# Debug dumps of the attention selection state: extent of the score dump and the point in the attention phase where the SP queue issues the dumps

A Trainium2 kernel in raw Bass, reviewed for correctness before it was run.

## The reference

~~~python
import jax, jax.numpy as jnp
from jax import lax
import numpy as np
D_MODEL = 1024
BATCH = 1
SEQ = 1024
DEPTH = 2
DEC_BATCH = 1
DEC_SEQ = 32
PAST_LEN = 512
CHUNK = 64
N_MIXERS = 2
N_ATT = (DEPTH + N_MIXERS - 1) // N_MIXERS
N_REC = DEPTH // N_MIXERS
EPS = 1e-6
N_HEADS = 8
ATT_WIDTH = D_MODEL
HEAD_DIM = ATT_WIDTH // N_HEADS
N_KV_HEADS = 2
GROUP = N_HEADS // N_KV_HEADS
KV_WIDTH = N_KV_HEADS * HEAD_DIM
IDX_HEADS = 8
IDX_DIM = 128
MAX_SELECT = 256
QBLK = 128
ROPE_THETA = 10000.0
ATT_SCALE = HEAD_DIM ** -0.5
IDX_SCALE = (IDX_HEADS * IDX_DIM) ** -0.5
ATT_IN = 2 * ATT_WIDTH + 2 * KV_WIDTH + IDX_HEADS * IDX_DIM + IDX_DIM + IDX_HEADS
REC_HEADS = 8
REC_DK = 128
REC_DV = D_MODEL // REC_HEADS
REC_KW = REC_HEADS * REC_DK
REC_WIDTH = REC_HEADS * REC_DV
REC_IN = 2 * REC_KW + 2 * REC_WIDTH
kernel_name = 'dsa_hgrn2_streaming_step'
def split_cols(p, sizes):
    out = []
    off = 0
    for s in sizes:
        out.append(p[..., off:off + s])
        off += s
    return out
def rmsnorm(x, w):
    xf = x.astype(jnp.float32)
    y = xf * lax.rsqrt(jnp.mean(xf * xf, axis=-1, keepdims=True) + EPS)
    return (y * w.astype(jnp.float32)).astype(x.dtype)
def rope(x, pos):
    half = x.shape[-1] // 2
    inv = ROPE_THETA ** (-jnp.arange(half, dtype=jnp.float32) / half)
    ang = pos.astype(jnp.float32)[:, None] * inv[None, :]
    cos = jnp.cos(ang)[None, :, None, :]
    sin = jnp.sin(ang)[None, :, None, :]
    xf = x.astype(jnp.float32)
    x1, x2 = xf[..., :half], xf[..., half:]
    return jnp.concatenate([x1 * cos - x2 * sin, x2 * cos + x1 * sin], axis=-1).astype(x.dtype)
def attn_project(hn, w_in, pos):
    B, L, _ = hn.shape
    p = hn @ w_in
    q, k, v, z, qi, ki, wi = split_cols(p, [ATT_WIDTH, KV_WIDTH, KV_WIDTH, ATT_WIDTH, IDX_HEADS * IDX_DIM, IDX_DIM, IDX_HEADS])
    q = rope(q.reshape(B, L, N_HEADS, HEAD_DIM), pos)
    k = rope(k.reshape(B, L, N_KV_HEADS, HEAD_DIM), pos)
    v = v.reshape(B, L, N_KV_HEADS, HEAD_DIM)
    qi = rope(qi.reshape(B, L, IDX_HEADS, IDX_DIM), pos)
    ki = rope(ki.reshape(B, L, 1, IDX_DIM), pos)[:, :, 0]
    return q, k, v, z, qi, ki, wi
def dsa_attend(q, qi, wi, q_pos, k, v, ki, k_pos, n_sel):
    B, T = q.shape[:2]
    f32 = jnp.float32
    idx_logits = jnp.einsum('bthd,bsd->bths', qi.astype(f32), ki.astype(f32))
    score = jnp.einsum('bth,bths->bts', wi.astype(f32) * IDX_SCALE, jax.nn.relu(idx_logits))
    q_chunk = q_pos // CHUNK
    admissible = (k_pos[None, :] // CHUNK) <= q_chunk[:, None]
    score = jnp.where(admissible[None], score, -jnp.inf)
    _, sel = lax.top_k(score, n_sel)
    valid = (k_pos[sel] // CHUNK) <= q_chunk[None, :, None]
    take = jax.vmap(lambda rows, ids: rows[ids])
    k_sel = take(k, sel)
    v_sel = take(v, sel)
    qg = q.reshape(B, T, N_KV_HEADS, GROUP, HEAD_DIM)
    logits = jnp.einsum('btkgd,btskd->btkgs', qg, k_sel).astype(f32) * ATT_SCALE
    logits = jnp.where(valid[:, :, None, None, :], logits, -jnp.inf)
    probs = jax.nn.softmax(logits, axis=-1).astype(v.dtype)
    o = jnp.einsum('btkgs,btskd->btkgd', probs, v_sel)
    return o.reshape(B, T, N_HEADS, HEAD_DIM)
def attn_out(o, z, w_out):
    B, L = o.shape[:2]
    return (o.reshape(B, L, ATT_WIDTH) * jax.nn.silu(z)) @ w_out
def attn_prompt(hn, w_in, w_out):
    B, L, _ = hn.shape
    pos = jnp.arange(L, dtype=jnp.int32)
    q, k, v, z, qi, ki, wi = attn_project(hn, w_in, pos)
    n_sel = min(MAX_SELECT, L // 4)
    def block(b):
        start = b * QBLK
        sl = lambda a: lax.dynamic_slice_in_dim(a, start, QBLK, axis=1)
        qpos = start + jnp.arange(QBLK, dtype=jnp.int32)
        return dsa_attend(sl(q), sl(qi), sl(wi), qpos, k, v, ki, pos, n_sel)
    o = lax.map(block, jnp.arange(L // QBLK, dtype=jnp.int32))
    o = jnp.moveaxis(o, 0, 1).reshape(B, L, N_HEADS, HEAD_DIM)
    return attn_out(o, z, w_out), k, v, ki
def attn_sample(hn, w_in, w_out, ck, cv, cki):
    B, T, _ = hn.shape
    past = ck.shape[1]
    pos = past + jnp.arange(T, dtype=jnp.int32)
    q, k, v, z, qi, ki, wi = attn_project(hn, w_in, pos)
    k_all = jnp.concatenate([ck.astype(k.dtype), k], axis=1)
    v_all = jnp.concatenate([cv.astype(v.dtype), v], axis=1)
    ki_all = jnp.concatenate([cki.astype(ki.dtype), ki], axis=1)
    k_pos = jnp.arange(past + T, dtype=jnp.int32)
    n_sel = min(MAX_SELECT, (past + T) // 4)
    o = dsa_attend(q, qi, wi, pos, k_all, v_all, ki_all, k_pos, n_sel)
    return attn_out(o, z, w_out), k, v, ki
def rec_project(hn, w_in, lb):
    B, L, _ = hn.shape
    p = hn @ w_in
    q, fp, vi, z = split_cols(p, [REC_KW, REC_KW, REC_WIDTH, REC_WIDTH])
    f = lb + (1.0 - lb) * jax.nn.sigmoid(fp.astype(jnp.float32))
    q = jax.nn.silu(q.astype(jnp.float32)).reshape(B, L, REC_HEADS, REC_DK)
    g = jnp.log(f).reshape(B, L, REC_HEADS, REC_DK)
    k = (1.0 - f).reshape(B, L, REC_HEADS, REC_DK)
    v = vi.astype(jnp.float32).reshape(B, L, REC_HEADS, REC_DV)
    return q, k, v, g, z
def rec_chunk(S0, q, k, v, g):
    C = q.shape[1]
    b = jnp.cumsum(g, axis=1)
    causal = jnp.tril(jnp.ones((C, C), dtype=bool))
    diff = jnp.minimum(b[:, :, None] - b[:, None, :], 0.0)
    decay = jnp.where(causal[None, :, :, None, None], jnp.exp(diff), 0.0)
    scores = jnp.einsum('bthk,bshk,btshk->bhts', q, k, decay)
    o = jnp.einsum('bhts,bshv->bthv', scores, v) + jnp.einsum('bthk,bhkv->bthv', q * jnp.exp(b), S0)
    b_last = b[:, -1]
    S = jnp.exp(b_last)[..., None] * S0 + jnp.einsum('bshk,bshv->bhkv', k * jnp.exp(b_last[:, None] - b), v)
    return o, S
def rec_out(o, z, gnorm, w_out, dtype):
    B, L = o.shape[:2]
    o = o * lax.rsqrt(jnp.mean(o * o, axis=-1, keepdims=True) + EPS) * gnorm.astype(jnp.float32)
    o = o.reshape(B, L, REC_WIDTH) * jax.nn.silu(z.astype(jnp.float32))
    return o.astype(dtype) @ w_out
def rec_prompt(hn, w_in, w_out, gnorm, lb):
    B, L, _ = hn.shape
    q, k, v, g, z = rec_project(hn, w_in, lb)
    S0 = jnp.zeros((B, REC_HEADS, REC_DK, REC_DV), jnp.float32)
    n = L // CHUNK
    to_chunks = lambda a: jnp.moveaxis(a.reshape((B, n, CHUNK) + a.shape[2:]), 1, 0)
    def step(S, xs):
        o, S = rec_chunk(S, *xs)
        return S, o
    S, o = lax.scan(step, S0, (to_chunks(q), to_chunks(k), to_chunks(v), to_chunks(g)))
    o = jnp.moveaxis(o, 0, 1).reshape(B, L, REC_HEADS, REC_DV)
    return rec_out(o, z, gnorm, w_out, hn.dtype), S.astype(hn.dtype)
def rec_sample(hn, w_in, w_out, gnorm, lb, S0):
    q, k, v, g, z = rec_project(hn, w_in, lb)
    o, S = rec_chunk(S0.astype(jnp.float32), q, k, v, g)
    return rec_out(o, z, gnorm, w_out, hn.dtype), S.astype(S0.dtype)
def setup_inputs(seed: int = 0) -> dict:
    key = jax.random.key(seed)
    ks = jax.random.split(key, 14)
    nrm = lambda kk, shape, scale: jax.random.normal(kk, shape, jnp.float32) * scale
    return {
        'x_prompt': nrm(ks[0], (BATCH, SEQ, D_MODEL), 1.0),
        'x_sample': nrm(ks[1], (DEC_BATCH, DEC_SEQ, D_MODEL), 1.0),
        'cache_k': nrm(ks[2], (N_ATT, DEC_BATCH, PAST_LEN, N_KV_HEADS, HEAD_DIM), 1.0),
        'cache_v': nrm(ks[3], (N_ATT, DEC_BATCH, PAST_LEN, N_KV_HEADS, HEAD_DIM), 1.0),
        'cache_kidx': nrm(ks[4], (N_ATT, DEC_BATCH, PAST_LEN, IDX_DIM), 1.0),
        'state_rec': nrm(ks[5], (N_REC, DEC_BATCH, REC_HEADS, REC_DK, REC_DV), 0.3),
        'norm_w': 1.0 + nrm(ks[6], (DEPTH, D_MODEL), 0.02),
        'final_norm_w': 1.0 + nrm(ks[7], (D_MODEL,), 0.02),
        'att_w_in': nrm(ks[8], (N_ATT, D_MODEL, ATT_IN), D_MODEL ** -0.5),
        'att_w_out': nrm(ks[9], (N_ATT, ATT_WIDTH, D_MODEL), ATT_WIDTH ** -0.5),
        'rec_w_in': nrm(ks[10], (N_REC, D_MODEL, REC_IN), D_MODEL ** -0.5),
        'rec_w_out': nrm(ks[11], (N_REC, REC_WIDTH, D_MODEL), REC_WIDTH ** -0.5),
        'rec_gnorm_w': 1.0 + nrm(ks[12], (N_REC, REC_HEADS, REC_DV), 0.02),
        'rec_lb_logits': nrm(ks[13], (N_REC, REC_KW), 0.5),
    }
def reference(x_prompt, x_sample, cache_k, cache_v, cache_kidx, state_rec, norm_w, final_norm_w,
              att_w_in, att_w_out, rec_w_in, rec_w_out, rec_gnorm_w, rec_lb_logits):
    p_lb = jax.nn.softmax(rec_lb_logits.astype(jnp.float32), axis=0)
    lb = jnp.cumsum(p_lb, axis=0) - p_lb[0]
    h = x_prompt
    kp, vp, kip, sp = [], [], [], []
    for i in range(DEPTH):
        j = i // N_MIXERS
        hn = rmsnorm(h, norm_w[i])
        if i % N_MIXERS == 0:
            out, k, v, ki = attn_prompt(hn, att_w_in[j], att_w_out[j])
            kp.append(k)
            vp.append(v)
            kip.append(ki)
        else:
            out, s = rec_prompt(hn, rec_w_in[j], rec_w_out[j], rec_gnorm_w[j], lb[j])
            sp.append(s)
        h = h + out
    y_prompt = rmsnorm(h, final_norm_w)
    h = x_sample
    ks_, vs_, kis_, ss_ = [], [], [], []
    for i in range(DEPTH):
        j = i // N_MIXERS
        hn = rmsnorm(h, norm_w[i])
        if i % N_MIXERS == 0:
            out, k, v, ki = attn_sample(hn, att_w_in[j], att_w_out[j], cache_k[j], cache_v[j], cache_kidx[j])
            ks_.append(k)
            vs_.append(v)
            kis_.append(ki)
        else:
            out, s = rec_sample(hn, rec_w_in[j], rec_w_out[j], rec_gnorm_w[j], lb[j], state_rec[j])
            ss_.append(s)
        h = h + out
    y_sample = rmsnorm(h, final_norm_w)
    k_prompt = jnp.stack(kp)
    v_prompt = jnp.stack(vp)
    kidx_prompt = jnp.stack(kip)
    state_rec_prompt = jnp.stack(sp)
    k_sample = jnp.stack(ks_)
    v_sample = jnp.stack(vs_)
    kidx_sample = jnp.stack(kis_)
    state_rec_sample = jnp.stack(ss_)
    return (y_prompt, y_sample, k_prompt, v_prompt, kidx_prompt, state_rec_prompt,
            k_sample, v_sample, kidx_sample, state_rec_sample)
_drawn_inputs = setup_inputs
def setup_inputs(seed=0):
    import zlib
    import numpy as np
    out = dict(_drawn_inputs(seed))
    spreads = {}
    factors = {'state_rec': 7.621, 'final_norm_w': 2.863, 'rec_gnorm_w': 5.538}
    for name, (base, spread) in spreads.items():
        noise = np.random.default_rng([zlib.crc32(name.encode()), seed]).standard_normal(out[name].shape)
        drawn = base * np.exp(spread * noise) if base else spread * noise
        out[name] = __import__('jax').numpy.asarray(drawn.astype(out[name].dtype))
    for name, factor in factors.items():
        out[name] = (out[name] * factor).astype(out[name].dtype)
    return out
~~~

## The kernel before

This version failed with a data race:

~~~text
RaceCondition: Single-core race (core 0)
WRITE(score_68) without proper synchronization with prior op READ(score_68) that updates v_stored to 48, but this WRITE only waited on v_stored >= 32. The prior op is SDMA packets on HWDGE queue of SP (qSPDynamicHW) engines 0,1,2,3,4,5,6,7,8,9,10,11,12,13,14,15 (#108 on engine 0).
Prior Instruction I-340 :  SP DMACopy wait:S[logits_ready]>=64 out=[dt.float32@dbg_set:[[4768, 128], [1, 4768]]] in=[dt.float32@score_68_set:[[4768, 128], [1, 4768]]] queue=qSPDynamicHW mode=Copy oob_is_err=True cce_op=AluOpType.bypass single_packet=False ant_dge_precooked=True  update:S[v_stored]+=16
Current Instruction I-14326 : DVE TensorScalarPtr out=[dt.float32@score_68_set+4224:[[4768, 32], [1, 544]]] in=[dt.float32@ranks_85_set:[[1024, 32], [1, 544]], 1000000000000000000000000000000] op0=AluOpType.mult reverse0=False op1=AluOpType.bypass reverse1=False apply_transpose=False is_tensor_scalar_addr=False is_scalar_tensor_tensor=False is_tensor_tensor_scan=False negate_second_output=False  update:S[mark_order]++1
~~~

Parts that the change does not touch are left out, as marked.

~~~python
from contextlib import ExitStack
import numpy as np
import concourse.bass as bass
from concourse import mybir
ALU = mybir.AluOpType
ACT = mybir.ActivationFunctionType
AX = mybir.AxisListType
F32 = mybir.dt.float32
F32R = mybir.dt.float32r
BF16 = mybir.dt.bfloat16
U32 = mybir.dt.uint32
U8 = mybir.dt.uint8
P = 128
D = 1024
KT = D // P
SEQ, DEC, PAST = 1024, 32, 512
T = SEQ + DEC
NT = (T + P - 1) // P
SAMPLE = NT - 1
CW = T // 3
EPS = 1e-6
HEADS, KVH, GROUP, HD = 8, 2, 4, 128
IH = 8
ATT_SCALE = HD ** -0.5
IDX_SCALE = (IH * 128) ** -0.5
SEL_PROMPT, SEL_SAMPLE = 256, (PAST + DEC) // 4
BLK = 64
KEYS_S = PAST + DEC
FAR = -3.0e38
OFF = 1.0e30
Q0, K0, V0, Z0, QI0, KI0, WI0 = 0, 1024, 1280, 1536, 2560, 3584, 3712
VW = KVH * HD + IH
W_SLOTS = 3
TILES = [KI0] + [QI0 + P * i for i in range(IH)] + [K0 + P * i for i in range(KVH)]
for _i in range(HEADS):
    TILES += [Q0 + P * _i, Z0 + P * _i]
RH, DK, DV = 8, 128, 128
REC_Q, REC_F, REC_V, REC_Z = range(4)
REC_TILES = [(_part, _head) for _head in range(RH) for _part in (REC_F, REC_Q, REC_V, REC_Z)]
REC_SLOTS = 3
LEVELS = 6
G_FLOOR = 1.0e-19
def rows(t):
    return DEC if t == SAMPLE else P
def span(t):
    return slice(t * P, t * P + rows(t))
def keys(t):
    return KEYS_S if t == SAMPLE else P * (t + 1)
class Space:
    def __init__(self, nc, start):
        self.nc, self.at = nc, start
    def __call__(self, name, shape, dt=F32):
        t = self.nc.alloc_sbuf_tensor_at(name, shape, dt, offset=self.at)
        size = (2 if dt == BF16 else 4) * int(np.prod(shape[1:]))
        self.at += (size + 31) // 32 * 32
        return t
BIG = KT * T * 4
def build(nc, io):
    with ExitStack() as ctx:
        def sem(name):
            return ctx.enter_context(nc.semaphore(name))
        ps = [ctx.enter_context(nc.psum_tensor(f"bank{i}", [P, 512], F32)) for i in range(4)]
        wide = ctx.enter_context(nc.psum_tensor("wide", [P, 4, 512], F32))
        space = Space(nc, (nc.sbuf_base + 31) // 32 * 32)
        ident = space("ident", [P, P])
        columns = space("columns", [P, 4, KT])
        half = space("minus_half", [P, 1])
        stats = space("stats", [P, 3, NT])
        hi_at, lo_at, third_at = (space.at + i * BIG for i in range(3))
        rest_at = space.at + 3 * BIG
        S = dict(io=io, sem=sem, ps=ps, wide=wide, ident=ident, columns=columns, half=half, stats=stats,
                 lo_at=lo_at, third_at=third_at, rest_at=rest_at)
        S["hn_hi"] = Space(nc, hi_at)("hn_hi", [P, KT, T], F32R)
        S["hn_lo"] = Space(nc, lo_at)("hn_lo", [P, KT, T], F32R)
        S["gT"] = Space(nc, third_at)("qiT_zT_gT", [P, KT, T])
        S["pT"] = Space(nc, hi_at)("pT", [P, 2, 8, GROUP, P])
        S["wf_raw"] = Space(nc, hi_at)("wf_raw", [P, KT, D])
        S["wf_lo"] = Space(nc, hi_at)("wf_lo", [P, KT, D], F32R)
        S["wf_hi"] = Space(nc, lo_at)("wf_hi", [P, KT, D], F32R)
        S["rw_raw"] = Space(nc, third_at)("rw_raw", [P, REC_SLOTS, KT, P])
        S["rw_lo"] = Space(nc, third_at)("rw_lo", [P, REC_SLOTS, KT, P], F32R)
        S["rw_hi"] = Space(nc, third_at + REC_SLOTS * KT * P * 4)("rw_hi", [P, REC_SLOTS, KT, P], F32R)
        S["rec_raw_in"] = [sem(f"rec_raw_in{i}") for i in range(REC_SLOTS)]
        S["rec_hi_done"], S["rec_lo_done"] = sem("rw_hi"), sem("rw_lo")
        S["dbg"] = nc.dram_tensor("dbg", (P, sum(keys(t) for t in range(2, NT))), F32, kind="Internal").ap()
        S["dbg2"] = nc.dram_tensor("dbg2", (P, 21), F32, kind="Internal").ap()
        S["dbg3"] = nc.dram_tensor("dbg3", (P, 35), F32, kind="Internal").ap()
        S["q_dram"] = nc.dram_tensor("q_rotated", (HEADS, HD, T), F32, kind="Internal").ap()
        S["h_dram"] = nc.dram_tensor("residual", (T, D), F32, kind="Internal").ap()
        S["g_dram"] = nc.dram_tensor("gated", (RH, DV, T), F32, kind="Internal").ap()
        space = Space(nc, rest_at)
        S["kT"] = space("kT", [P, KVH, T])
        S["kiT"] = space("kiT", [P, T])
        S["v"] = space("v", [P, NT, KVH * HD])
        S["kTs"] = space("kT_sample", [P, KVH, KEYS_S])
        S["cv"] = space("cache_v", [P, PAST // P, KVH * HD])
        S["score_at"] = space.at
        S["score"] = space("score", [P, sum(keys(t) for t in range(2, NT))])
        S["open"] = space("open_mask", [P, 3 * P])
        v_at = space.at - (3 * P + sum(keys(t) for t in range(2, NT)) - PAST // P * 384) * 4
        S["wv_raw"] = Space(nc, v_at)("wv_raw", [P, KT, VW])
        S["wv_lo"] = Space(nc, v_at)("wv_lo", [P, KT, VW], F32R)
        w_at = space.at
        S["w_raw"] = space("w_raw", [P, W_SLOTS, KT, P])
        S["w_lo"] = Space(nc, w_at)("w_lo", [P, W_SLOTS, KT, P], F32R)
        S["w_hi"] = space("w_hi", [P, W_SLOTS, KT, P], F32R)
        S["q_first"] = Space(nc, space.at)("q_first", [P, 2, HEADS, P])
        S["cos"] = space("cos", [P, T])
        S["sin"] = space("sin", [P, T])
        S["wo_at"] = w_at
        S["wo_raw"] = Space(nc, w_at)("wo_raw", [P, KT, D])
        S["wo_lo"] = Space(nc, w_at)("wo_lo", [P, KT, D], F32R)
        assert w_at + KT * D * 4 <= space.at
        ni = NT - 2
        S["counts"] = space("counts", [P, 2 * ni])
        S["limits"] = space("limits", [P, 3, ni])
        S["sel"] = space("select_state", [P, 5, ni])
        S["bits"] = space("bits", [P, 3, ni], U32)
        S["marks_at"] = space.at
        S["marks"] = space("marks", [P, 2, D], BF16)
        S["ranks"] = space("ranks", [P, D])
        S["wo_hi0_at"] = space.at
        parts = Space(nc, S["marks_at"])
        S["kiT_lo"], S["kiTs_hi"] = parts("kiT_lo", [P, T], F32R), parts("kiTs_hi", [P, KEYS_S], F32R)
        assert parts.at <= space.at
        S["wo_hi"] = [Space(nc, at)(f"wo_hi{n}", [P, KT, 512], F32R) for n, at in enumerate((space.at, rest_at))]
        S["wo_hi_done"], S["wo_lo_done"] = sem("wo_hi"), sem("wo_lo")
        S["raw_in"] = [sem(f"raw_in{i}") for i in range(W_SLOTS)]
        S["w_hi_done"], S["w_lo_done"] = sem("w_hi"), sem("w_lo")
        S["tables_in"], S["cache_in"] = sem("tables_in"), sem("cache_in")
        layers(nc, S, space)
def split_normed(dve, S, layer, bank, g, t, tr_ready, count, hi_done, lo_done, act_hi_done=None):
    r = rows(t)
    dve.wait_ge(tr_ready, count)
    x = bank.rearrange("p (k q) -> p k q", k=4)[:, :, 0:r]
    w = S["columns"][:, layer, 4 * g:4 * g + 4]
    hi = S["hn_hi"][:, 4 * g:4 * g + 4, span(t)]
    if act_hi_done:
        dve.wait_ge(act_hi_done, t + 1)
    else:
        own = count if layer else t + 1
        dve.tensor_tensor(hi, x, w.unsqueeze(2).to_broadcast([P, 4, r]), ALU.mult).then_inc(hi_done, 1)
        dve.wait_ge(hi_done, own)
    for k in range(4):
        last = dve.scalar_tensor_tensor(S["hn_lo"][:, 4 * g + k, span(t)], x[:, k], w[:, k:k + 1],
                                        hi[:, k].bitcast(F32), ALU.mult, ALU.subtract)
    last.then_inc(lo_done, 1)
def product(pe, out, left, right):
    passes = [(l, r) for k in range(KT) for l, r in ((left[0](k), right[0](k)), (left[0](k), right[1](k)),
                                                     (left[1](k), right[0](k)))]
    for n, (l, r) in enumerate(passes):
        last = pe.matmul(out, l, r, start=n == 0, stop=n == len(passes) - 1)
    return last
def out_weights_hi(act, S, c):
    (ks, cols), n = weight_pieces()[c], c // 2
    act.copy(S["wo_hi"][n][:, ks, :], S["wo_raw"][:, ks, cols]).then_inc(S["wo_hi_done"], 1)
def out_weights_lo(engine, S, c):
    (ks, cols), n = weight_pieces()[c], c // 2
    engine.wait_ge(S["wo_hi_done"], c + 1)
    engine.tensor_tensor(S["wo_lo"][:, ks, cols], S["wo_raw"][:, ks, cols], S["wo_hi"][n][:, ks, :].bitcast(F32),
                         ALU.subtract).then_inc(S["wo_lo_done"], 1)
def split_weights_hi(act, S, c):
    slot = c % W_SLOTS
    act.wait_ge(S["raw_in"][slot], 16 * (c // W_SLOTS + 1))
    act.copy(S["w_hi"][:, slot], S["w_raw"][:, slot]).then_inc(S["w_hi_done"], 1)
def split_weights_lo(pool, S, c):
    slot = c % W_SLOTS
    pool.wait_ge(S["w_hi_done"], c + 1)
    pool.tensor_tensor(S["w_lo"][:, slot], S["w_raw"][:, slot], S["w_hi"][:, slot].bitcast(F32),
                       ALU.subtract).then_inc(S["w_lo_done"], 1)
def token_block(t):
    return (slice(T - P, T), slice(P - DEC, P)) if t == SAMPLE else (span(t), slice(0, P))
def weight_pieces():
    return [(slice(4 * g, 4 * g + 4), slice(512 * n, 512 * (n + 1))) for n in range(2) for g in range(2)]
def output_product(pe, S, g_parts, w_parts, t, n, chunks):
    kinds = ((0, 0), (0, 1)) if t == SAMPLE else ((0, 0), (0, 1), (1, 0))
    for k in chunks:
        for x, y in kinds:
            last = pe.matmul(out_bank(S, t, n), g_parts[x][:, t % 2, k, :], w_parts[y][n][:, k, :],
                             start=k == 0 and (x, y) == kinds[0], stop=k == KT - 1 and (x, y) == kinds[-1])
    return last
def out_bank(S, t, n):
    return S["wide"][:, 2 + t, :] if t < 2 and n == 0 else S["ps"][(2 * t + n) % 4][:]
def norm_stats_pool(pool, stats, half, t, squares_ready, count, pool_order, rstd_ready):
    r = rows(t)
    pool.wait_ge(squares_ready, count)
    pool.tensor_scalar(stats[0:r, 1, t:t + 1], stats[0:r, 0, t:t + 1], 1.0 / D, EPS, ALU.mult,
                       ALU.add).then_inc(pool_order, 1)
    pool.wait_ge(pool_order, t + 1)
    pool.tensor_tensor(stats[0:r, 2, t:t + 1], stats[0:r, 1, t:t + 1], half[0:r, :],
                       ALU.pow).then_inc(rstd_ready, 1)
def token_rows(io, t):
    if t == SAMPLE:
        return io["x_sample"][0]
    return io["x_prompt"][0, span(t), :]
def cached_keys(score):
    return score[:, 0:PAST // P * 384].rearrange("p (b c) -> p b c", b=PAST // P)
def layers(nc, S, space):
    swapped = space("swapped", [P, 3, CW])
    relu = space("relu", [P, 2, 512])
# ... lines 201 to 229 left out
def input_norm(nc, S):
# ... lines 231 to 239 left out
    FIRST_WEIGHT = 3
# ... lines 241 to 248 left out
    KV = KVH * HD
    def sync(sp):
# ... lines 251 to 269 left out
        for name in ("cos", "sin", "limits"):
            sp.dma_start(S[name][:], io[name]).then_inc(S["tables_in"], 16)
        ck = cached_keys(S["score"])
        sp.dma_start(ck[:, :, 0:256], io["cache_k"][0, 0].rearrange("(b p) h d -> p b (h d)", p=P)).then_inc(S["cache_in"], 16)
        sp.dma_start(ck[:, :, 256:384], io["cache_kidx"][0, 0].rearrange("(b p) d -> p b d", p=P)).then_inc(S["cache_in"], 16)
# ... lines 275 to 386 left out
def attention_project(nc, S):
    io, sem, ps, wide, hn = S["io"], S["sem"], S["ps"], S["wide"], (S["hn_hi"], S["hn_lo"])
    zT, kT, kiT, v, ident, q_dram = S["gT"], S["kT"], S["kiT"], S["v"], S["ident"], S["q_dram"]
    kTs, cv, score, opened = S["kTs"], S["cv"], S["score"], S["open"]
    w_in = io["att_w_in"][0].rearrange("(k p) c -> p k c", p=P)
    qiT = zT[:, 0:2]
# ... lines 393 to 398 left out
    for t in itiles:
        at[t] = off
        off += keys(t)
    score_groups = [[(0, 2), (0, 3), (0, 4), (1, 4)], [(0, 5), (1, 5), (0, 6), (1, 6)],
                    [(0, 7), (1, 7), (0, SAMPLE), (1, SAMPLE)]]
    units, split_after = [], {}
    for c, col in enumerate(tiles):
        for part in range(3):
# ... lines 407 to 410 left out
            else:
# ... lines 412 to 415 left out
                if 2 <= c <= IH + 1:
                    units += [("score", c - 2, piece, t) for piece, t in score_groups[part]]
    N = len(units)
    dves = [u[0] == "rope" for u in units]
    n_act = list(range(N + 1))
    n_dve = [sum(dves[:i]) for i in range(N + 1)]
    n_rope = [sum(u[0] in ("rope", "q") for u in units[:i]) for i in range(N + 1)]
    n_q = [sum(u[0] == "q" for u in units[:i]) for i in range(N + 1)]
    n_score = [sum(u[0] == "score" for u in units[:i]) for i in range(N + 1)]
    last_of_tile = {u[1]: i for i, u in enumerate(units) if u[0] != "score"}
    after = {}
    for c in range(SLOTS, len(tiles)):
        projected = [i for i, u in enumerate(units) if u[0] != "score" and u[1] == c - SLOTS + 1]
        after.setdefault(projected[1], []).append(c)
    after_pool = {i + (units[i + 1][0] == "score"): cs for i, cs in after.items()}
    BITS, PACE = 31, 5000
    rope_last = max(i for i, u in enumerate(units) if u[0] == "rope")
# ... lines 433 to 449 left out
    KIS_AFTER = 5
# ... lines 451 to 461 left out
    k_tr, k_out, stored, open_done = sem("k_tr"), sem("k_out"), [sem("stored0"), sem("stored1")], sem("open_done")
    v_stored = sem("v_stored")
    raw, w_hi, w_lo = S["w_raw"], S["w_hi"], S["w_lo"]
    w = (w_hi, w_lo)
# ... lines 466 to 468 left out
    NI = len(itiles)
    SIGNED = (itiles.index(6), itiles.index(7))
    signs = S["signs"]
    k_rows = ranks[:, 0:768].rearrange("p (s c) -> p s c", s=2)
    ck = cached_keys(score)
    if True:
        def sync(sp):
# ... lines 476 to 495 left out
            for c in range(SLOTS, len(tiles) + SLOTS):
# ... lines 497 to 500 left out
                if c == SLOTS:
                    sp.wait_ge(v_read, NT)
                    sp.dma_start(io["v_prompt"][0, 0].rearrange("(t p) h d -> p t (h d)", p=P), v[:, 0:SAMPLE, :]).then_inc(v_stored, 16)
                    sp.dma_start(io["v_sample"][0, 0].rearrange("t h d -> t (h d)"), v[0:DEC, SAMPLE, :]).then_inc(v_stored, 16)
                for i in range(done, last_of_tile[c - SLOTS] + 1):
                    if i in rows_before:
# ... lines 507 to 510 left out
        def rows_stored(engine):
            engine.wait_ge(stored[0], 32 * ((NT + 1) // 2))
            engine.wait_ge(stored[1], 32 * (NT // 2))
        S["rows_stored"], S["v_stored"], S["open_done"], S["cache_out"] = rows_stored, v_stored, open_done, cache_out
        S["units_read"], S["ropes_read"], S["k_rows_out"] = (act_read, n_act[N]), (dve_read, n_dve[N]), k_out
        def tensor(pe):
# ... lines 517 to 534 left out
            for i, (kind, c, part, target) in enumerate(units):
# ... lines 536 to 544 left out
                bank = ps[i % 4]
                if kind != "score" and c > seen:
                    seen = c
                    pe.wait_ge(lo_done, seen + 1)
# ... lines 549 to 551 left out
                else:
                    t, n = target, keys(target)
                    size = n if n <= 512 else n // 2
                    if units[i - 1][0] != "score":
                        pe.wait_ge(idx_lo_done, 1 + 3 * (c + 1) + (2 if (part, t) == score_groups[0][0] else 3))
                    of_keys = [x[:, part * size:(part + 1) * size] for x in (kis if t == SAMPLE else ki)]
# ... lines 558 to 562 left out
        def scalar(act):
# ... lines 564 to 573 left out
            def count_signs(step):
                act.wait_ge(proposed, step + 1)
                for i in SIGNED:
                    t = itiles[i]
                    act.activation(signs[0:rows(t), 0:keys(t)], score[0:rows(t), at[t]:at[t] + keys(t)], ACT.Sign,
                                   bias=bits[0:rows(t), (step + 1) % 2, i:i + 1].bitcast(F32), scale=-1.0,
                                   accum_out=counts[0:rows(t), i:i + 1]).then_inc(act_counted, 1)
                    act.wait_ge(act_counted, len(SIGNED) * step + SIGNED.index(i) + 1)
            counted = 0
            for i, (kind, c, part, target) in enumerate(units):
# ... lines 584 to 602 left out
                else:
                    s, r, n = n_score[i], rows(target), keys(target)
                    size = n if n <= 512 else n // 2
                    if s >= 2:
# ... lines 607 to 663 left out
        def vector(dve):
# ... lines 665 to 672 left out
            def tile(i, t):
                return score[0:rows(t), at[t]:at[t] + keys(t)]
            def close(t):
                if t != SAMPLE:
                    step(dve.memset(score[0:BLK, at[t] + keys(t) - BLK:at[t] + keys(t)], FAR))
            def flat(j):
                return sel[:, j, :]
# ... lines 680 to 690 left out
            def turn():
# ... lines 692 to 695 left out
                for i, t in enumerate(itiles):
                    step(dve.tensor_scalar(sel[:, 3, i:i + 1], flat(2)[:, i:i + 1], -2.0 if i in SIGNED else -1.0,
                                           keys(t) + 1.0, ALU.mult, ALU.add))
                for i, t in enumerate(itiles):
                    r = rows(t)
# ... lines 701 to 705 left out
            def count(i, t, bound, op, first):
                r = rows(t)
                dve.wait_ge(order, n_order - (i > 0))
                step(dve.tensor_scalar(marks[0:r, i % 2, 0:keys(t)], tile(i, t), bound, 0.0, op, ALU.add,
                                       accum_out=counts[0:r, first + i:first + i + 1]))
            def search(n):
# ... lines 712 to 722 left out
                    if i not in SIGNED:
                        count(i, t, bits[0:rows(t), (n + 1) % 2, i:i + 1].bitcast(F32), ALU.is_lt, 0)
                decide()
            def next_float():
                found, up = bits[:, BITS % 2, :], bits[:, (BITS + 1) % 2, :]
                link(dve.tensor_scalar(up, found, 0x7F800000, None, ALU.bitwise_and))
                link(dve.tensor_scalar(up.bitcast(F32), up.bitcast(F32), 2.0 ** -23, None, ALU.mult))
                link(dve.tensor_tensor(up.bitcast(F32), found.bitcast(F32), up.bitcast(F32), ALU.add))
                link(dve.memset(counts[:, 0:NI], 0.0))
                for i in SIGNED:
                    t = itiles[i]
                    count(i, t, bits[0:rows(t), (BITS + 1) % 2, i:i + 1].bitcast(F32), ALU.is_ge, 0)
                dve.wait_ge(order, n_order)
                link(dve.tensor_tensor(bits[:, 2, :], counts[:, 0:NI], flat(2), ALU.is_ge))
                for i in range(NI):
                    if i not in SIGNED:
                        step(dve.memset(bits[:, 2, i:i + 1], 0))
                dve.wait_ge(order, n_order)
                link(dve.copy_predicated(found, bits[:, 2, :], up))
            dve.wait_ge(const_in, 48)
            work = [begin, turn]
            begun = False
            for i, (kind, c, part, target) in enumerate(units):
                if kind == "rope":
                    dve.wait_ge(act_read, n_act[i + 1])
                    dst = rotated(i)
                    dve.tensor_tensor(dst, ps[i % 4][:, 0:CW], cos[:, part * CW:(part + 1) * CW],
                                      ALU.mult).then_inc(dve_read, 1)
                elif kind == "score":
                    s, r, n, h = n_score[i], rows(target), keys(target), c
                    size = n if n <= 512 else n // 2
                    dst = score[0:r, at[target] + part * size:at[target] + (part + 1) * size]
                    if s == 0:
                        dve.wait_ge(v_read, NT)
                        dve.wait_ge(cache_tr, 3)
                    dve.wait_ge(act_read, n_act[i + 1])
                    if h == 0:
                        dve.tensor_scalar(dst, relu[0:r, s % 2, 0:size], wi[0:r, target, h:h + 1], None,
                                          ALU.mult).then_inc(scored, 1)
                    else:
                        dve.wait_ge(scored, s)
                        dve.scalar_tensor_tensor(dst, relu[0:r, s % 2, 0:size], wi[0:r, target, h:h + 1], dst,
                                                 ALU.mult, ALU.add).then_inc(scored, 1)
                if i in split_after:
                    rope = split_after[i]
                    hi, lo = halves(rope)
                    dve.wait_ge(idx_hi_done, split_count(rope))
                    dve.tensor_tensor(lo, rotated(rope), hi.bitcast(F32), ALU.subtract).then_inc(idx_lo_done, 1)
                if i == KIS_AFTER:
                    dve.wait_ge(idx_hi_done, kis_count)
                    dve.tensor_tensor(kis[1][:], kiTs[:], kis[0][:].bitcast(F32), ALU.subtract).then_inc(idx_lo_done, 1)
                if kind != "score" and n_score[i] == n_score[N]:
                    if not begun:
                        begun = True
                        dve.wait_ge(scored, n_score[i])
                    if kind == "rope" and work:
                        work.pop(0)()
            for n in range(BITS):
                search(n)
            next_float()
    return dict(sync=sync, tensor=tensor, scalar=scalar, gpsimd=gpsimd, vector=vector)
def attention(nc, S):
    sem, ps, wide, pT, q_dram = S["sem"], S["ps"], S["wide"], S["pT"], S["q_dram"]
    gT, kT, v, ident = S["gT"], S["kT"], S["v"], S["ident"]
    kTs, cv, score, opened = S["kTs"], S["cv"], S["score"], S["open"]
    items = [(t, h) for t in range(NT) for h in range(HEADS)]
    N, LAG, RING = len(items), 4, 5
    masks, off = {0: opened[:, 0:P], 1: opened[:, P:3 * P]}, 0
    for t in range(2, NT):
        masks[t] = score[0:rows(t), off:off + keys(t)]
        off += keys(t)
    def banks(i):
        n = (keys(items[i][0]) + P - 1) // P
        return [(a, min(4, n - a)) for a in range(0, n, 4)]
    first_bank = [sum(len(banks(j)) for j in range(i)) for i in range(N + 1)]
    def key_rows(t, j):
        return DEC if t == SAMPLE and j == PAST // P else P
    keys_done = sem("sample_keys_done")
    logits_ready, logits_read, exp_done = sem("logits_ready"), sem("logits_read"), sem("exp_done")
    probs_ready, pT_ready, pT_out = sem("probs_ready"), sem("pT_ready"), sem("pT_out")
    mixed, gated, order, inv_done = sem("mixed"), sem("gated"), sem("mark_order"), sem("inv_done")
    counts, limits, sel, bits, marks, ranks = (S[n] for n in ("counts", "limits", "sel", "bits", "marks", "ranks"))
    logits = wide[:].rearrange("p (s b) c -> p s (b c)", s=2)
    q_in, wo_in = [sem("q_in0"), sem("q_in1")], sem("wo_in")
    w_out = S["io"]["att_w_out"][0].rearrange("(k p) c -> p k c", p=P)
    space = Space(nc, S["lo_at"])
    probs = space("probs", [P, RING, SEQ])
    low = space("low", [P, 3, N])
    q_next = space("q_tile", [P, 2, HEADS, P])
    S["marks_read"] = (logits_read, N - HEADS + 1)
    q_in_first = [sem("q_in_first0"), sem("q_in_first1")]
    def queries(t):
        return (S["q_first"] if t < 2 else q_next)[:, t % 2]
    def wait_queries(engine, t):
        if t < 2:
            engine.wait_ge(q_in_first[t], 16)
        else:
            engine.wait_ge(q_in[t % 2], 16 * (t // 2))
    if True:
        def sync(sp):
            for t in range(NT):
                if t == 2:
                    sp.wait_ge(logits_ready, 1)
                elif t >= 4:
                    sp.wait_ge(logits_ready, HEADS * (t - 1))
                sp.dma_start(queries(t)[:, :, 0:rows(t)],
                             q_dram[:, :, span(t)].rearrange("h p t -> p h t")).then_inc(
                                 q_in_first[t] if t < 2 else q_in[t % 2], 16)
                if t == 3:
                    sp.wait_ge(logits_ready, 2 * HEADS)
                    for ks, cols in weight_pieces():
                        sp.dma_start(S["wo_raw"][:, ks, cols], w_out[:, ks, cols]).then_inc(wo_in, 16)
            S["rows_stored"](sp)
            sp.wait_ge(S["v_stored"], 32)
            sp.wait_ge(wo_in, 64)
            sp.wait_ge(logits_ready, N - 8)
            sp.dma_start(S["dbg"], S["score"][:]).then_inc(S["v_stored"], 16)
            sp.dma_start(S["dbg2"], S["bits"][:].rearrange("p a b -> p (a b)").bitcast(F32)).then_inc(S["v_stored"], 16)
            sp.dma_start(S["dbg3"], S["sel"][:].rearrange("p a b -> p (a b)")).then_inc(S["v_stored"], 16)
            sp.wait_ge(S["v_stored"], 80)
        def gpsimd(pool):
            def divide(i):
                t, h = items[i]
                r, n = rows(t), keys(t)
                pool.wait_ge(inv_done, i + 1)
                pool.tensor_scalar(probs[0:r, i % RING, 0:n], probs[0:r, i % RING, 0:n], low[0:r, 2, i:i + 1], None,
                                   ALU.mult).then_inc(probs_ready, 1)
            pool.tensor_copy(kTs[:, :, PAST:], kT[:, :, SEQ:T]).then_inc(keys_done, 1)
            for i in range(N):
                divide(i)
        def tensor(pe):
            def multiply(i):
                t, h = items[i]
                n = keys(t)
                if t == SAMPLE:
                    pe.wait_ge(keys_done, 1)
                if i >= 2:
                    pe.wait_ge(logits_read, i - 1)
                if h == 0:
                    wait_queries(pe, t)
                src = kTs if t == SAMPLE else kT
                for a in range(0, n, 512):
                    e = min(n, a + 512)
                    last = pe.matmul(logits[0:rows(t), i % 2, a:e], queries(t)[:, h, 0:rows(t)],
                                     src[:, h // GROUP, a:e], start=True, stop=True)
                last.then_inc(logits_ready, 1)
            def transpose(i):
                t, h = items[i]
                r = rows(t)
                pe.wait_ge(probs_ready, i + 1)
                for u, (a, n) in enumerate(banks(i), first_bank[i]):
                    if u >= 2:
                        pe.wait_ge(pT_out, u - 1)
                    for j in range(a, a + n):
                        kr = key_rows(t, j)
                        last = pe.transpose(ps[u % 2][0:kr, (j - a) * P:(j - a) * P + r],
                                            probs[0:r, i % RING, j * P:j * P + kr], ident[0:r, 0:r])
                    last.then_inc(pT_ready, 1)
            def mix(g, quarter):
                t, h = items[4 * g]
                kv, r = h // GROUP, rows(t)
                if quarter == 0:
                    pe.wait_ge(pT_out, first_bank[4 * g + 4])
                    if g >= 2:
                        pe.wait_ge(gated, g - 1)
                n = (keys(t) + P - 1) // P
                for j in range((n * quarter + 3) // 4, (n * (quarter + 1) + 3) // 4):
                    kr = key_rows(t, j)
                    src = cv[:, j] if t == SAMPLE and j < PAST // P else v[0:kr, SAMPLE if t == SAMPLE else j]
                    last = pe.matmul(ps[2 + g % 2][:, 0:4 * r].rearrange("p (g q) -> p g q", g=4),
                                     src[:, kv * HD:(kv + 1) * HD], pT[0:kr, g % 2, j, :, 0:r],
                                     start=j == 0, stop=j == n - 1)
                    if j == n - 1:
                        last.then_inc(mixed, 1)
            pe.wait_ge(S["k_rows_out"], NT)
            pe.wait_ge(S["cache_out"], 3)
            for i in range(N + LAG + 4):
                if i == LAG:
                    pe.wait_ge(*S["units_read"])
                    pe.wait_ge(*S["ropes_read"])
                if i < N:
                    multiply(i)
                if 0 <= i - LAG < N:
                    transpose(i - LAG)
                if i >= N:
                    if i == N:
                        pe.wait_ge(logits_read, N)
                    S["early_out"](pe, i - N)
                if i >= LAG + 4:
                    mix((i - LAG - 4) // 4, (i - LAG) % 4)
            pe.wait_ge(gated, 2 * NT)
        def vector(dve):
            n_order = 0
            def link(instruction):
                nonlocal n_order
                n_order += 1
                instruction.then_inc(order, 1)
                dve.wait_ge(order, n_order)
            def marking(t):
                i, r, n, x = t - 2, rows(t), keys(t), masks[t]
                sign, bound, left = (sel[0:r, j, i:i + 1] for j in (1, 3, 4))
                above, on, rank = marks[0:r, 0, 0:n], marks[0:r, 1, 0:n], ranks[0:r, 0:n]
                def start():
                    link(dve.tensor_tensor(bound, bits[0:r, 1, i:i + 1].bitcast(F32), sign, ALU.mult))
                    link(dve.tensor_scalar(x, x, sign, None, ALU.mult))
                    if t != SAMPLE:
                        link(dve.memset(x[0:BLK, n - BLK:n], FAR))
                return [
                    start,
                    lambda: link(dve.tensor_scalar(above, x, bound, 0.0, ALU.is_gt, ALU.add,
                                                   accum_out=counts[0:r, i:i + 1])),
                    lambda: link(dve.tensor_scalar(on, x, bound, None, ALU.is_equal)),
                    lambda: link(dve.tensor_tensor(left, limits[0:r, 0, i:i + 1], counts[0:r, i:i + 1], ALU.subtract)),
                    lambda: link(dve.tensor_tensor_scan(rank, on, on, 0.0, ALU.add, ALU.max)),
                    lambda: link(dve.scalar_tensor_tensor(rank, rank, left, on, ALU.is_le, ALU.mult)),
                    lambda: link(dve.scalar_tensor_tensor(rank, rank, 1.0, above, ALU.subtract, ALU.add)),
                    lambda: link(dve.tensor_scalar(x, rank, OFF, None, ALU.mult)),
                ]
            def shift(i):
                t, h = items[i]
                r, n = rows(t), keys(t)
                dve.wait_ge(logits_ready, i + 1)
                if i >= RING:
                    dve.wait_ge(pT_ready, first_bank[i - RING + 1])
                dve.tensor_tensor_reduce(out=probs[0:r, i % RING, 0:n], in0=logits[0:r, i % 2, 0:n],
                                         in1=masks[t], scale=-ATT_SCALE, scalar=3.0e38, op0=ALU.add,
                                         op1=ALU.min, accum_out=low[0:r, 0, i:i + 1]).then_inc(logits_read, 1)
            def gate(g):
                t, h = items[4 * g]
                dve.wait_ge(mixed, g + 1)
                dve.tensor_tensor(gT[:, h:h + 4, span(t)],
                                  ps[2 + g % 2][:, 0:4 * rows(t)].rearrange("p (g q) -> p g q", g=4),
# ... lines 955 to 978 left out
        def scalar(act):
            for i in range(N + LAG):
                if i < N:
                    t, h = items[i]
                    r, n = rows(t), keys(t)
                    act.wait_ge(logits_read, i + 1)
                    act.activation(probs[0:r, i % RING, 0:n], probs[0:r, i % RING, 0:n], ACT.Exp, scale=-1.0,
                                   bias=low[0:r, 0, i:i + 1], accum_out=low[0:r, 1, i:i + 1]).then_inc(exp_done, 1)
# ... lines 987 to 1158 left out
def recurrence(nc, S):
    io, sem, ps, wide, hn = S["io"], S["sem"], S["ps"], S["wide"], (S["hn_hi"], S["hn_lo"])
    g_dram, ident, columns, half = S["g_dram"], S["ident"], S["columns"], S["half"]
    SLOTS = REC_SLOTS
    PER_HEAD = 12
# ... lines 1164 to 1188 left out
    by_act = [u[0] in ("k_T", "v_T", "out") for u in products]
    n_act = [sum(by_act[:i]) for i in range(len(products) + 1)]
    n_dve = [i - n for i, n in enumerate(n_act)]
    def states_done(head):
# ... lines 1193 to 1202 left out
    STORED = RH - 2
# ... lines 1204 to 1248 left out
    EARLY = RH - 1
# ... lines 1250 to 1798 left out
INPUTS = ["x_prompt", "x_sample", "cache_k", "cache_v", "cache_kidx", "state_rec", "norm_w", "final_norm_w",
          "att_w_in", "att_w_out", "rec_w_in", "rec_w_out", "rec_gnorm_w", "rec_lb_logits"]
OUTPUTS = [("y_prompt", (1, SEQ, D)), ("y_sample", (1, DEC, D)), ("k_prompt", (1, 1, SEQ, KVH, HD)),
# ... lines 1802 to 1824 left out
def kernel(**inputs):
# ... lines 1826 to 1831 left out
    for name, a in given.items():
        arrays[f"in_{name}"] = a
        io[name] = nc.dram_tensor(f"in_{name}", a.shape, mybir.dt.from_np(a.dtype), kind="ExternalInput").ap()
    for name, shape in OUTPUTS:
        io[name] = nc.dram_tensor(f"out_{name}", shape, F32, kind="ExternalOutput").ap()
# ... lines 1837 to 1840 left out
~~~

## The change

The kernel copies its top-k selection state to internal DRAM tensors so that it can be compared with the reference. The score dump now covers only the 4224 columns of prompt tiles 2 to 7 and leaves out the sample tile, which DVE was still rewriting. The SP queue now waits for `logits_read` to reach N - 4, so the sample tile's marking is finished before `score`, `bits` and `sel` are read. The computation itself is unchanged.

~~~diff
--- before.py
+++ after.py
@@ -81,9 +81,9 @@
         S["rw_lo"] = Space(nc, third_at)("rw_lo", [P, REC_SLOTS, KT, P], F32R)
         S["rw_hi"] = Space(nc, third_at + REC_SLOTS * KT * P * 4)("rw_hi", [P, REC_SLOTS, KT, P], F32R)
         S["rec_raw_in"] = [sem(f"rec_raw_in{i}") for i in range(REC_SLOTS)]
         S["rec_hi_done"], S["rec_lo_done"] = sem("rw_hi"), sem("rw_lo")
-        S["dbg"] = nc.dram_tensor("dbg", (P, sum(keys(t) for t in range(2, NT))), F32, kind="Internal").ap()
+        S["dbg"] = nc.dram_tensor("dbg", (P, 4224), F32, kind="Internal").ap()
         S["dbg2"] = nc.dram_tensor("dbg2", (P, 21), F32, kind="Internal").ap()
         S["dbg3"] = nc.dram_tensor("dbg3", (P, 35), F32, kind="Internal").ap()
         S["q_dram"] = nc.dram_tensor("q_rotated", (HEADS, HD, T), F32, kind="Internal").ap()
         S["h_dram"] = nc.dram_tensor("residual", (T, D), F32, kind="Internal").ap()
@@ -834,10 +834,10 @@
                         sp.dma_start(S["wo_raw"][:, ks, cols], w_out[:, ks, cols]).then_inc(wo_in, 16)
             S["rows_stored"](sp)
             sp.wait_ge(S["v_stored"], 32)
             sp.wait_ge(wo_in, 64)
-            sp.wait_ge(logits_ready, N - 8)
-            sp.dma_start(S["dbg"], S["score"][:]).then_inc(S["v_stored"], 16)
+            sp.wait_ge(logits_read, N - 4)
+            sp.dma_start(S["dbg"], S["score"][:, 0:4224]).then_inc(S["v_stored"], 16)
             sp.dma_start(S["dbg2"], S["bits"][:].rearrange("p a b -> p (a b)").bitcast(F32)).then_inc(S["v_stored"], 16)
             sp.dma_start(S["dbg3"], S["sel"][:].rearrange("p a b -> p (a b)")).then_inc(S["v_stored"], 16)
             sp.wait_ge(S["v_stored"], 80)
         def gpsimd(pool):
~~~

## The check

The check is the build for the chip, then a run in the instruction-level simulator with its race detector on. The run must end, and the outputs must be finite and agree with the reference within bounds. The ways it can end:

A. it passes
B. a data race: two accesses to the same memory (SBUF, PSUM or DRAM) that nothing orders, a PSUM bank conflict among them
C. a semaphore race: a wait that different increments can meet, or an increment or clear that is not ordered with a wait and can change what the wait sees
D. deadlock or hang: instructions wait on each other for ever, whether the build finds the cycle, the simulator stops, or the run times out
E. NaN or inf turns up in an output or on the way
F. wrong values: finite, but they differ from the reference by more than the check allows
G. a read of memory that was never written or still holds another tile's data, or an access out of bounds
H. the build refuses the kernel: no space, an operand or instruction that the hardware rules do not allow, or a check of the builder such as low-precision accumulation
I. the chip stops the program with an error

## The review, before the run

**Sizes.** `NT` is 9, `SAMPLE` is 8 and N is 72. `keys(2..7)` are 384, 512, 640, 768, 896 and 1024, which sum to 4224. The sample mask then starts at column 4224, the address in the earlier report. Source and `dbg` are both [128, 4224]. `dbg2` is 3*7 = 21 columns and `dbg3` is 5*7 = 35. Shapes are safe.

**The old race.** The write was the last step of `marking(8)`, `x, rank, OFF`, at columns 4224 and up. Those columns are no longer read. `logits_read >= 68` means `shift(67)`, a sample item, has completed. DVE must finish `marking(8)` before the first sample `shift(64)`, and every marking step is a `link` with its own wait. So the marking writes to prompt masks and to `sel` rows 3 and 4 are ordered before the dumps. That conflict is closed.

**Semaphore counts.** `v_stored` gets 2*16 from the v stores, and SP waits for 32 before issuing the dumps. Three dumps add 48, and the final wait is 80. `logits_read` is raised only by DVE, in order, and reaches 72. A wait for 68 is met exactly and can be reached.

**Deadlock.** Before the new wait, SP has issued every query tile and all four `wo_raw` pieces. Nothing visible that DVE needs for `shift(67)` comes from SP afterwards. Safe as far as shown.

**Later writers of `score` columns 0 to 4223.** This place deserves the least trust. The dump moves about 2.1 MB, and its full completion count shows that its reads are over (the Trainium skill, "DMA: Bandwidth & Descriptors"). The only visible wait for it is `sp.wait_ge(S["v_stored"], 80)`, on SP. No other visible engine waits for `v_stored` above 32, and the earlier report shows DVE knowing only 32.

The prompt masks are dead after `shift(63)`, and the layout invites early reuse. `S["score_at"] = space.at` is exported for an overlay. `S["early_out"](pe, i - N)` starts output products inside the attention loop. These read `g_parts[x][:, t % 2, k, :]`, a hi and a lo buffer of [128, 2, 8, 128]. Each takes 8192 bytes per partition, 16384 together.

Where can they live at that moment?
- `pT` fills 32768 of the 33792 bytes at `hi_at`.
- `probs`, `low` and `q_tile` take about 29.5 KB of the 33792 at `lo_at`, and `gT` fills the third region.
- `wo_hi1` covers `kT`, `kiT` and the start of `v`.
- `wo_raw`/`wo_lo` take 32768 bytes from `w_at`.
- `wo_hi0` runs from about 194.7 KB to 211.1 KB (units of 1000 bytes, before `sbuf_base`). About 208 KiB is usable (the Trainium skill, "SBUF — State Buffer"), so almost nothing is left above it.
- `marks` plus `ranks` hold only 8192 bytes.

The dead prompt masks hold 4224*4 = 16896 bytes, which just fits both halves. The omitted lines are not visible, so this is an inference. At least one half almost has to land there, and both fit.

The split of gated tiles 0 and 1 must be finished before the early products that use them. Its writer can be released by mask-read progress such as `logits_read`, without waiting for 48 on `v_stored`. SP's own wait on `shift(67)` covers the ACT work that DVE had waited on, a few items back, but no later write by ACT or Pool. A write to this region could therefore be unordered with the dump on either side. A happens-before detector reports that even when the times do not overlap. Moving the wait from `logits_ready` 64 to `logits_read` 68 pushes the dump further into the reuse window.

**Uninitialised reads.** `sel[32:128, 4, 6]` may never be written, because `left` uses `0:r` with r = 32. `dbg3` copies it. It goes only to internal DRAM, though the check for a read of memory that was never written could object. Score columns 0 to 4223 are written on all 128 partitions.

**Numerics.** The Sign-based count rejects a candidate equal to the k-th value. `next_float` restores it by testing the next float with `is_ge`, and the parity arithmetic (`-2k + keys + 1`) holds. No error is visible there. The dumps of selection state still suggest that a value mismatch was being chased, and this change repairs no values.

Chances: A 0.08, B 0.60, C 0.02, D 0.01, E 0.04, F 0.21, G 0.03, H 0.01, I 0.00.

Forecast: B

## The result

The version failed with a data race.

~~~text
RaceCondition: Single-core race (core 0)
READ(score_68) without proper synchronization with prior op WRITE(g_hi_109) which is Activation instruction #598, but this READ is only synchronized with Activation instructions through #594. The current op is SDMA packets on HWDGE queue of SP (qSPDynamicHW) engines 0,1,2,3,4,5,6,7,8,9,10,11,12,13,14,15 (#108 on engine 0).
Prior Instruction I-10985 : ACT TensorCopy wait:S[gated]>=8 out=[dt.float32r@g_hi_109_set:[[2048, 128], [1, 1024]]] in=[dt.float32@qiT_zT_gT_55_set:[[8448, 128], [1056, 8], [1, 128]]]  update:S[g_hi_done]++1
Current Instruction I-340 :  SP DMACopy wait:S[logits_read]>=68 out=[dt.float32@dbg_set:[[4224, 128], [1, 4224]]] in=[dt.float32@score_68_set:[[4768, 128], [1, 4224]]] queue=qSPDynamicHW mode=Copy oob_is_err=True cce_op=AluOpType.bypass single_packet=False ant_dge_precooked=True  update:S[v_stored]+=16
~~~

## The repair

A later version passed the same check. Against the failing version:

~~~diff
--- before.py
+++ after.py
@@ -829,23 +829,22 @@
                              q_dram[:, :, span(t)].rearrange("h p t -> p h t")).then_inc(
                                  q_in_first[t] if t < 2 else q_in[t % 2], 16)
                 if t == 3:
                     sp.wait_ge(logits_ready, 2 * HEADS)
                     for ks, cols in weight_pieces():
                         sp.dma_start(S["wo_raw"][:, ks, cols], w_out[:, ks, cols]).then_inc(wo_in, 16)
             S["rows_stored"](sp)
             sp.wait_ge(S["v_stored"], 32)
             sp.wait_ge(wo_in, 64)
-            sp.wait_ge(logits_read, N - 4)
-            sp.dma_start(S["dbg"], S["score"][:, 0:4224]).then_inc(S["v_stored"], 16)
+            sp.wait_ge(gated, 2 * NT - 1)
             sp.dma_start(S["dbg2"], S["bits"][:].rearrange("p a b -> p (a b)").bitcast(F32)).then_inc(S["v_stored"], 16)
             sp.dma_start(S["dbg3"], S["sel"][:].rearrange("p a b -> p (a b)")).then_inc(S["v_stored"], 16)
-            sp.wait_ge(S["v_stored"], 80)
+            sp.wait_ge(S["v_stored"], 64)
         def gpsimd(pool):
             def divide(i):
                 t, h = items[i]
                 r, n = rows(t), keys(t)
                 pool.wait_ge(inv_done, i + 1)
                 pool.tensor_scalar(probs[0:r, i % RING, 0:n], probs[0:r, i % RING, 0:n], low[0:r, 2, i:i + 1], None,
                                    ALU.mult).then_inc(probs_ready, 1)
             pool.tensor_copy(kTs[:, :, PAST:], kT[:, :, SEQ:T]).then_inc(keys_done, 1)
             for i in range(N):
~~~

## Why

The score dump reads memory that had already been given a second owner. `S["score"]` holds the selection masks, and the tool shows that `g_hi_109` overlaps its bytes. The reported write covers 1024 columns of a buffer of 2048 float32 columns per partition. It is an ACT copy that reads `qiT_zT_gT_55`, the gated attention output.

**What the change did.** The earlier report concerned the last marking step of the sample tile, at column 4224. The change stops the dump at that column, so this conflict is gone. The columns it keeps, 0 to 4223, hold the prompt masks of tiles 2 to 7. The tool shows that the kernel reuses at least some of these columns.

**When the write can start.** The ACT copy carries `wait:S[gated]>=8`. There are two gated groups per tile, so eight groups are tiles 0 to 3. `mix(g, quarter)` for group 7 is issued at loop trips 36 to 39 of PE, well before item 67. Not all of ACT's program before the copy is visible, so this bounds how early the copy could start and does not show when it did. The report calls the write the prior operation, so it ran before the dump.

**What SP had waited for.** `sp.wait_ge(logits_read, N - 4)` waits for 68, which is `shift(67)` on DVE, head 3 of the sample tile. What this wait tells SP about ACT has to pass through DVE. One visible link is the probability ring: `shift(67)` waits for `first_bank[63]`, so PE has transposed item 62. That needed Pool's `divide(62)`, which waits for `inv_done`. The step from there back to ACT's exp is not visible. By whichever link is strongest, the detector finds SP ordered after ACT up to #594. The copy is #598, four instructions later, and nothing SP waited for covers it. So the DMA's read of `score_68` races with it.

**The repair.** Deleting `sp.dma_start(S["dbg"], S["score"][:, 0:4224])` removes the race, because SP no longer reads those bytes. That is a cure of the conflict and not a silencing of the checker, but the score dump is given up.

`sp.wait_ge(S["v_stored"], 64)` is bookkeeping that the deletion requires. The v stores give 32 and two dumps give 32. The old wait for 80 could then never be met.

`sp.wait_ge(gated, 2 * NT - 1)` waits for 17 of 18 groups. It moves the two remaining dumps, of `bits` and `sel`, to a later point. The reported pair does not involve those two buffers. No run shows whether they needed the later wait, or whether the deletion alone would pass.

A later wait with the score dump kept would be no answer (not run). The dump would then record `g_hi` values wherever the two overlap, and further writes to the buffer's two slots could meet the DMA. One way to a useful dump is to read each mask after its marking and before a later owner writes its columns, with every such writer waiting for the DMA to complete (not run).

**Not settled.** The offset of `g_hi` inside `score` is not visible, nor whether a low half lies there too. The report names one pair, so other conflicts in the failing version, and whether this one was already in the version before, are unknown.

## On a chip

The missing order is real on a chip too, since the engines run unsynchronised except through semaphores (the Trainium skill, "Trainium Architecture — The Big Picture"). The harm visible in the code is limited to the dump: `dbg` is an internal DRAM tensor, and the racing DMA only reads `score`. The dump could contain old mask values, new `g_hi` values or a mixture, while the kernel's outputs would not change through this pair.

## The review in hindsight

The review chose B and named the area. The deciding step was the space account: "The dead prompt masks hold 4224*4 = 16896 bytes, which just fits both halves." It was marked as an inference, and the run confirms an overlap for `g_hi`.

The ordering argument was right as well: SP's wait "covers the ACT work that DVE had waited on, a few items back, but no later write by ACT or Pool". The tool's #594 against #598 is that gap.

There is one real flaw of emphasis. The section is headed "Later writers" and begins with the dump's completion count and the wait for 80. The reported pair runs the other way: the write came first and the read was not ordered after it, so the completion of the DMA played no part. The review came to this direction only at the end of the section, with what SP's wait covers, "on either side" and the dump pushed "further into the reuse window". It also suggested `logits_read` as a possible release for the writer, where the copy itself waits for `gated`.

## What to carry to other kernels

Before adding a debug read, find every tensor placed over the same bytes and ask who owns them at the moment of the read. Narrowing the range or delaying the read can move it away from one writer and leave it exposed to the buffer's next owner. A wait on one engine's semaphore tells of another engine only what the first had learned of it by then, directly or through other engines, so count that distance. When a dump is removed, lower the final wait on its semaphore by the increments that went with it.
